# A change to a kernel

A Trainium2 kernel in Tile. Each change is traced through the code before it is run; then its result is given, and at the end why.

## The inputs

From the reference program:

~~~python
D_MODEL = 1024
BATCH = 1
SEQ = 2048
DEPTH = 1
DEC_BATCH = 8
DEC_SEQ = 1
PAST_LEN = 512
PAGE_SIZE = 128
D_MIX = D_MODEL
D_ATT = D_MIX // 2
D_CHK = D_MIX - D_ATT
HEAD_DIM = 64
N_HEADS = D_ATT // HEAD_DIM
CHUNK = 128
CH_GROUP = 128
N_GROUPS = D_CHK // CH_GROUP
Q_BLOCK = 128
EPS = 1e-6
SCALE = HEAD_DIM ** -0.5
SPLIT_IDX = (D_ATT, 2 * D_ATT, 3 * D_ATT, 3 * D_ATT + N_HEADS, 4 * D_ATT + N_HEADS,
             4 * D_ATT + N_HEADS + D_CHK, 4 * D_ATT + N_HEADS + 2 * D_CHK)
D_IN = 4 * D_ATT + N_HEADS + 3 * D_CHK
kernel_name = 'hymba_fox_chunk_gmlp_decode_step'
_drawn_inputs = setup_inputs
def setup_inputs(seed: int = 0) -> dict:
    key = jax.random.key(seed)
    ks = jax.random.split(key, 16)
    f32 = jnp.float32
    n_pages = PAST_LEN // PAGE_SIZE
    n_used = DEC_BATCH * n_pages
    n_phys = n_used + (n_used + 3) // 4
    nrm = jax.random.normal
    x_prompt = nrm(ks[0], (BATCH, SEQ, D_MODEL), f32)
    x_sample = nrm(ks[1], (DEC_BATCH, DEC_SEQ, D_MODEL), f32)
    cache_k = nrm(ks[2], (DEPTH, n_phys, PAGE_SIZE, N_HEADS, HEAD_DIM), f32)
    cache_v = nrm(ks[3], (DEPTH, n_phys, PAGE_SIZE, N_HEADS, HEAD_DIM), f32)
    cache_logf = jax.nn.log_sigmoid(3.0 + nrm(ks[4], (DEPTH, n_phys, PAGE_SIZE, N_HEADS), f32))
    page_table = jax.random.permutation(ks[5], n_phys)[:n_used].reshape(DEC_BATCH, n_pages).astype(jnp.int32)
    g_norm = 1.0 + 0.02 * nrm(ks[6], (DEPTH, D_MODEL), f32)
    w_in = nrm(ks[7], (DEPTH, D_MODEL, D_IN), f32) * D_MODEL ** -0.5
    b_f = 3.0 + 0.5 * nrm(ks[8], (DEPTH, N_HEADS), f32)
    g_q = 1.0 + 0.02 * nrm(ks[9], (DEPTH, HEAD_DIM), f32)
    g_k = 1.0 + 0.02 * nrm(ks[10], (DEPTH, HEAD_DIM), f32)
    g_v = 1.0 + 0.02 * nrm(ks[11], (DEPTH, D_CHK), f32)
    w_s = nrm(ks[12], (DEPTH, N_GROUPS, CHUNK, CHUNK), f32) * CHUNK ** -0.5
    b_s = 1.0 + 0.1 * nrm(ks[13], (DEPTH, N_GROUPS, CHUNK), f32)
    w_out = nrm(ks[14], (DEPTH, D_MIX, D_MODEL), f32) * D_MIX ** -0.5
    return {'x_prompt': x_prompt, 'x_sample': x_sample, 'cache_k': cache_k, 'cache_v': cache_v,
            'cache_logf': cache_logf, 'page_table': page_table, 'g_norm': g_norm, 'w_in': w_in,
            'b_f': b_f, 'g_q': g_q, 'g_k': g_k, 'g_v': g_v, 'w_s': w_s, 'b_s': b_s, 'w_out': w_out}
def setup_inputs(seed=0):
    import zlib
    import numpy as np
    out = dict(_drawn_inputs(seed))
    spreads = {}
    factors = {'cache_logf': 3.08, 'g_norm': 2.721, 'g_q': 25.047, 'g_v': 7.463}
    for name, (base, spread) in spreads.items():
        noise = np.random.default_rng([zlib.crc32(name.encode()), seed]).standard_normal(out[name].shape)
        drawn = base * np.exp(spread * noise) if base else spread * noise
        out[name] = __import__('jax').numpy.asarray(drawn.astype(out[name].dtype))
    for name, factor in factors.items():
        out[name] = (out[name] * factor).astype(out[name].dtype)
    return out
~~~

## The kernel

This version passes the check below. Parts that the changes do not touch are left out, as marked.

~~~python
from contextlib import ExitStack
import concourse.bass as bass
import concourse.tile as tile
from concourse import bass_utils, mybir
from concourse.masks import make_identity
from concourse._compat import with_exitstack
F32 = mybir.dt.float32
F32R = mybir.dt.float32r
BF16 = mybir.dt.bfloat16
I32 = mybir.dt.int32
AF = mybir.ActivationFunctionType
ALU = mybir.AluOpType
AX = mybir.AxisListType
PSUM = bass.MemoryType.PSUM
DRAM = bass.MemoryType.DRAM
P = 128
SEQ = 2048
D = 1024
KT = D // P
NT = SEQ // P
NH = 8
HD = 64
NG = 4
EPS = 1e-6
SCALE = HD ** -0.5
BIG = 1e30
DB = 8
NPG = 4
D_IN = 3592
OQ, OK, OV, OF = 0, 512, 1024, 1536
OZA, OU, OGV, OZC = 1544, 2056, 2568, 3080
NCP = 2
FILL = 0.38
LAG = 4600.0
AVLAG = 3
NPAIR = 5
WK = 10
FGAP = 1800.0
NSC = 2
NTP = 3
NAV = 2
KB0 = (0, 4, 12, 24)
QCS = (0, 1, 2, 3)
POOLSUM = (0, 1, 2, 3)
AHEAD = 0.6
QLEAD = 4
PRE = 1.2
DEC = (3300, 10000, 5000, 18000)
DSTART = 3
OAHEAD = 2
KORDER = (4, 5, 6, 7, 0, 1, 2, 3)
WOENG = ('act',)
OFIRST = 2
PAIRS = (14,)
TLAG = 1300.0
TLAG0 = 1300.0
ACLAG = 4000.0
@with_exitstack
def hymba_step(ctx, tc, x_prompt, x_sample, cache_k, cache_v, cache_logf, page_table, g_norm, w_in,
               b_f, g_q, g_k, g_v, w_s, b_s, w_out,
               y_prompt, y_sample, k_prompt, v_prompt, logf_prompt,
               k_sample, v_sample, logf_sample, gv_sample):
    nc = tc.nc
    n_phys = cache_k.shape[1]
    x = x_prompt[0]
    xs = x_sample.rearrange("b s d -> (b s) d")
    w = w_in[0]
    wo = w_out[0]
    y = y_prompt[0]
    ys = y_sample.rearrange("b s d -> (b s) d")
    k_out = k_prompt[0, 0].rearrange("s h d -> s (h d)")
    v_out = v_prompt[0, 0].rearrange("s h d -> s (h d)")
    lf_out = logf_prompt[0, 0]
    ks_out = k_sample[0].rearrange("b s h d -> (b s) (h d)")
    vs_out = v_sample[0].rearrange("b s h d -> (b s) (h d)")
    lfs_out = logf_sample[0].rearrange("b s h -> (b s) h")
    gvs_out = gv_sample[0].rearrange("b s g c -> (b s) (g c)")
    ck = cache_k[0].rearrange("n p h d -> n p (h d)")
    cv = cache_v[0].rearrange("n p h d -> n p (h d)")
    clf = cache_logf[0]
    const = ctx.enter_context(tc.tile_pool(name="const", bufs=1))
    big = ctx.enter_context(tc.tile_pool(name="big", bufs=16))
    med = ctx.enter_context(tc.tile_pool(name="med", bufs=11))
    wk = ctx.enter_context(tc.tile_pool(name="wk", bufs=WK))
    sm = ctx.enter_context(tc.tile_pool(name="sm", bufs=12))
    dr = ctx.enter_context(tc.tile_pool(name="dr", bufs=1, space=DRAM))
    cnt = [0]
    def tname(t):
        cnt[0] += 1
        return f"{t}_{cnt[0]}"
    def s8(dt=F32, t="s8"):
        return big.tile([P, 2048], dt, tag="s8", name=tname(t))
    def s4(dt=F32, t="s4"):
        return med.tile([P, D], dt, tag="s4", name=tname(t))
    def raw2():
        return med.tile([P, 512], F32, tag="raw", bufs=3, name=tname("raw"))
    def s2(dt=F32, t="s2"):
        return wk.tile([P, 512], dt, tag="t2", name=tname(t))
    def small(n):
        return sm.tile([P, 8], F32, tag="sm", name=tname("sm"))[:, :n]
    pool_of = {}
    def bank(tag, n=512):
        pool, bufs = pool_of[tag]
        return pool.tile([P, n], F32, tag=tag, bufs=bufs, name=tname(tag))
    class Pe:
        clock = 0.0
        waiting = []
        given = 0
        decode, steps = 1e12, None
    def pe(ns):
        Pe.clock += ns
    def later(ns, fn):
        Pe.given += 1
        Pe.waiting.append((Pe.clock + ns, Pe.given, fn))
        Pe.waiting.sort(key=lambda w_: w_[:2])
    def pump(all_=False):
        while Pe.waiting and (all_ or Pe.waiting[0][0] <= Pe.clock):
            Pe.waiting.pop(0)[2]()
        if not all_ and Pe.clock >= Pe.decode:
            Pe.decode = Pe.clock + (next(Pe.steps, None) or 1e12)
    def mm(out, lhsT, rhs, start, stop, ns):
        nc.tensor.matmul(out, lhsT, rhs, start=start, stop=stop)
        pe(ns)
    def transpose(out, in_, idn):
        nc.tensor.transpose(out, in_, idn)
        pe(109)
    ctx.enter_context(tc.manual_schedule(engines={mybir.EngineType.PE}))
    ident = const.tile([P, P], F32, name="ident")
    make_identity(nc, ident)
    identb = const.tile([P, P], BF16, name="identb")
    nc.vector.tensor_copy(identb, ident)
    maskf = s2(t="maskf")[:, :P]
    nc.gpsimd.memset(maskf, 0.0)
    nc.gpsimd.affine_select(maskf, maskf, pattern=[[-1, P]], compare_op=ALU.is_ge, fill=BIG,
                            base=0, channel_multiplier=1)
    maskb = const.tile([P, 2, P], BF16, name="maskb")
    nc.vector.tensor_copy(maskb[:, 0], maskf)
    maskg = s2(t="maskg")[:, :P]
    nc.gpsimd.memset(maskg, 0.0)
    nc.gpsimd.affine_select(maskg, maskg, pattern=[[1, P]], compare_op=ALU.is_ge, fill=BIG,
                            base=0, channel_multiplier=-1)
    nc.vector.tensor_copy(maskb[:, 1], maskg)
    mhalf = const.tile([P, 8], F32, name="mhalf")
    nc.gpsimd.memset(mhalf, -0.5)
    zero1 = const.tile([P, 1], F32, name="zero1")
    nc.gpsimd.memset(zero1, 0.0)
    pt_sb = const.tile([1, DB * NPG], I32, name="pt_sb")
    gT = const.tile([P, KT], F32, name="gT")
    nc.scalar.dma_start(gT, g_norm[0].rearrange("(k p) -> p k", p=P), allow_slow_non_contiguous=True)
    gqk = const.tile([P, 2, HD], F32, name="gqk")
    bfb = const.tile([P, NH], F32, name="bfb")
    gvT = const.tile([P, NG], F32, name="gvT")
    bsb = const.tile([P, NG, P], F32, name="bsb")
    w00 = const.tile([DB, NG], F32, name="w00")
    fz_all = const.tile([P, NT, NH], F32, name="fz_all")
    last = const.tile([NH, 4], F32, name="last")
    kbias = const.tile([P, NH, 40], F32, name="kbias")
    qref = const.tile([P, NH, 4], F32, name="qref")
    wst = s4(F32R, "wst").rearrange("s (g t) -> s g t", g=NG)
    hTs = const.tile([P, KT, 40], F32R, name="hTs")
    qk_hi = dr.tile([2 * 512, SEQ], F32, name="qk_hi")
    qk_lo = dr.tile([2 * 512, SEQ], F32, name="qk_lo")
    v_st = dr.tile([SEQ, NH, P], F32, name="v_st")
    mixT = dr.tile([512, SEQ], F32, name="mixT")
    mT = dr.tile([512, SEQ], F32, name="mT")
    zT = dr.tile([512, SEQ], F32, name="zT")
    aT = dr.tile([2, 512, SEQ], F32, name="aT")
    cT = dr.tile([NH, SEQ], F32, name="cT")
    rT = dr.tile([NH, SEQ], F32, name="rT")
    p_s = dr.tile([DB, D_IN], F32, name="p_s")
    q_s = dr.tile([DB, 512], F32, name="q_s")
    kept = dr.tile([P, 512], F32, name="kept")
    ones_d = dr.tile([2, SEQ], F32, name="ones_d")
    mrow = dr.tile([NH, 2, SEQ], F32, name="mrow")
    lastd = dr.tile([NH, 4], F32, name="lastd")
    tiny = dr.tile([3, DB, NH], F32, name="tiny")
    def rstd_of(ss, n, rows, inv_n):
        r = small(n)[:rows]
        nc.gpsimd.tensor_scalar(r, ss, inv_n, EPS, op0=ALU.mult, op1=ALU.add)
        nc.gpsimd.tensor_tensor(r, r, mhalf[:rows, :n], op=ALU.pow)
        return r
    def split(hi, lo, src, eng):
        if eng == "act":
            nc.scalar.copy(hi, src)
        elif eng == "dve":
            nc.vector.tensor_copy(hi, src)
        else:
            nc.gpsimd.tensor_scalar(hi, src, 1.0, 0.0, op0=ALU.mult, op1=ALU.add)
        nc.vector.tensor_tensor(lo, src, hi.bitcast(F32), op=ALU.subtract)
    def split_weights(hi, lo, src, g, eng):
        if eng == "act":
            nc.scalar.activation(hi, src, AF.Copy, scale=g)
        else:
            nc.gpsimd.tensor_scalar(hi, src, g, 0.0, op0=ALU.mult, op1=ALU.add)
        nc.vector.scalar_tensor_tensor(lo, src, g, hi.bitcast(F32), op0=ALU.mult, op1=ALU.subtract)
    def log_sigmoid(out, z, rows, n, take):
        a, b, c, e = (take(n)[:rows] for _ in range(4))
        nc.vector.tensor_scalar(a, z, -1.0, None, op0=ALU.mult)
        nc.vector.tensor_tensor(a, a, z, op=ALU.min)
        nc.scalar.activation(e, a, AF.Exp, bias=zero1[:rows])
        nc.vector.tensor_scalar(b, e, 2.0, None, op0=ALU.add)
        nc.vector.reciprocal(b, b)
        nc.vector.tensor_tensor(b, b, e, op=ALU.mult)
        nc.vector.tensor_tensor(a, b, b, op=ALU.mult)
        nc.vector.tensor_scalar(c, a, 1.0 / 17.0, None, op0=ALU.mult)
        for k in range(15, 1, -2):
            nc.vector.scalar_tensor_tensor(c, c, 1.0 / k, a, op0=ALU.add, op1=ALU.mult)
        nc.vector.tensor_scalar(b, b, 2.0, None, op0=ALU.mult)
        nc.vector.scalar_tensor_tensor(c, c, 1.0, b, op0=ALU.add, op1=ALU.mult)
        nc.vector.scalar_tensor_tensor(out, z, 0.0, c, op0=ALU.min, op1=ALU.subtract)
    def load_unit(segs, raws=None):
        n = sum(m for _, m in segs)
        out = []
        for k in range(KT):
            if k % 2 == 0:
                hi, lo = (s4(F32R, t)[:, :2 * n].rearrange("p (k f) -> p k f", k=2) for t in ("wh", "wl"))
            raw = (raws[k] if raws else raw2())[:, :n]
            c0 = 0
            for (o, m) in segs:
                nc.sync.dma_start(raw[:, c0:c0 + m], w[k * P:(k + 1) * P, o:o + m])
                c0 += m
            split_weights(hi[:, k % 2], lo[:, k % 2], raw, gT[:, k:k + 1], "pool" if k % 2 else "act")
            out.append((hi[:, k % 2], lo[:, k % 2]))
        return out
    hT = []
    def norm_tile(xa, xv, rows=P):
        nc.sync.dma_start(xv, xa)
        junk = wk.tile([P, D], BF16, tag="t2", name=tname("junk"))[:rows]
        ss = small(1)[:rows]
        nc.scalar.activation(junk, xv, AF.Square, bias=zero1[:rows], accum_out=ss)
        r = rstd_of(ss, 1, rows, 1.0 / D)
        nc.vector.tensor_scalar(xv, xv, r, None, op0=ALU.mult)
        return xv
    xpair = {}
    def norm_prompt(i):
        if i < NT - 4:
            if i % 2 == 0:
                xpair[i // 2] = s8(t="xp")
            xv = xpair[i // 2][:, (i % 2) * D:(i % 2 + 1) * D]
        else:
            xv = s4(t="xt")
        return norm_tile(x[i * P:(i + 1) * P], xv)
    def turn_tile(i, hv):
        c, j = i // 4, i % 4
        if j == 0:
            hT.append([tuple(s8(F32R, t).rearrange("p (k t) -> p k t", k=4) for t in ("hh", "hl"))
                       for _ in range(2)])
        for b in range(2):
            hi, lo = hT[c][b]
            pt = bank("tp")
            for k in range(4):
                kk = 4 * b + k
                transpose(pt[:, k * P:(k + 1) * P], hv[:, kk * P:(kk + 1) * P], ident)
            p3 = pt.rearrange("p (k t) -> p k t", k=4)
            sl = (slice(None), slice(None), slice(j * P, (j + 1) * P))
            split(hi[sl], lo[sl], p3, "act")
    def turn_sample(hv):
        pt = bank("tp")
        for k in range(KT):
            transpose(pt[:, k * DB:(k + 1) * DB], hv[:, k * P:(k + 1) * P], ident[:DB, :DB])
        p3 = pt[:, :KT * DB].rearrange("p (k t) -> p k t", k=KT)
        nc.vector.memset(hTs.bitcast(F32), 0.0)
        split(hTs[:, :, 0:DB], hTs[:, :, 32:32 + DB], p3, "act")
    def together(*gens):
        gens = list(gens)
        while gens:
            for g in list(gens):
                if next(g, None) is None:
                    gens.remove(g)
                else:
                    pump()
    def tok_products(unit, n, i):
        t = slice((i % 4) * P, (i % 4 + 1) * P)
        po = bank("acc")
        for k in range(KT):
            wh, wl = unit[k]
            hi, lo = (a[:, k % 4, t] for a in hT[i // 4][k // 4])
            mm(po[:, :n], hi, wh, k == 0, False, n * 0.422)
            mm(po[:, :n], hi, wl, False, False, n * 0.422)
            mm(po[:, :n], lo, wh, False, k == KT - 1, n * 0.422)
            yield 1
        return po
    def sample_products(unit, n, segs):
        po = bank("acc")
        for k in range(KT):
            wh, wl = unit[k]
            mm(po[:40, :n], hTs[:, k], wh, k == 0, False, n * 0.422)
            mm(po[:40, :n], hTs[:, k], wl, False, k == KT - 1, n * 0.422)
            yield 1
        t = s2()
        nc.scalar.copy(t[:DB, :n], po[32:32 + DB, :n])
        nc.vector.tensor_tensor(t[:DB, :n], t[:DB, :n], po[:DB, :n], op=ALU.add)
        c0 = 0
        for (o, m) in segs:
            nc.gpsimd.dma_start(p_s[:, o:o + m], t[:DB, c0:c0 + m])
            c0 += m
    def normed(src, n, width, rows=P):
        sq = s2(t="sq")[:rows, :n * width]
        nc.scalar.activation(sq, src, AF.Square, bias=zero1[:rows])
        ss = small(n)[:rows]
        nc.vector.tensor_reduce(ss, sq.rearrange("p (n d) -> p n d", n=n), axis=AX.X, op=ALU.add)
        r = rstd_of(ss, n, rows, 1.0 / width)
        o = s2(t="nrm")[:rows]
        ov = o[:, :n * width].rearrange("p (n d) -> p n d", n=n)
        nc.vector.tensor_tensor(ov, src.rearrange("p (n d) -> p n d", n=n),
                                r.unsqueeze(2).to_broadcast([rows, n, width]), op=ALU.mult)
        return o, ov
    def mul_g(ov, a, b, gap, width, rows=P):
        nc.vector.tensor_tensor(ov[:, a:b], ov[:, a:b], gap.unsqueeze(1).to_broadcast([rows, b - a, width]),
                                op=ALU.mult)
    def qkv_tile(u, unit, i):
        po = yield from tok_products(unit, 392 if u == 3 else 384, i)
        t0 = i * P
        hs = list(range(6 * u, 6 * u + 6))
        nq = len([h for h in hs if h < 8])
        nk = len([h for h in hs if 8 <= h < 16])
        nv = len([h for h in hs if h >= 16])
        m = nq + nk
        if m:
            o, ov = normed(po[:, :m * HD], m, HD)
            if nq:
                mul_g(ov, 0, nq, gqk[:, 0], HD)
            if nk:
                mul_g(ov, nq, m, gqk[:, 1], HD)
                h0 = hs[nq] - 8
                nc.sync.dma_start(k_out[t0:t0 + P, h0 * HD:(h0 + nk) * HD], o[:, nq * HD:m * HD])
            cols = m * HD
            f0 = hs[0] * HD
            def turn():
                pt = bank("tp")
                for j in range(m // 2):
                    transpose(pt[:, j * P:(j + 1) * P], o[:, j * P:(j + 1) * P], ident)
                hi, lo = s2(F32R, "qkh")[:, :cols], s2(F32R, "qkl")[:, :cols]
                split(hi, lo, pt[:, :cols], "act")
                for src, dst in ((hi, qk_hi), (lo, qk_lo)):
                    nc.sync.dma_start(dst[f0:f0 + cols, t0:t0 + P].rearrange("(j p) t -> p j t", p=P),
                                      src.rearrange("p (j t) -> p j t", t=P).bitcast(F32))
            later(LAG, turn)
        if nv:
            c0 = m * HD
            h0 = hs[m] - 16
            vo = s2(t="vo")
            nc.scalar.copy(vo[:, :nv * HD], po[:, c0:c0 + nv * HD])
            nc.sync.dma_start(v_out[t0:t0 + P, h0 * HD:(h0 + nv) * HD], vo[:, :nv * HD])
            for a in range(0, nv, 4):
                b = min(nv, a + 4)
                sv = s2(F32R, "vs")[:, :(b - a) * P].rearrange("p (n e) -> p n e", e=P)
                pv = po[:, c0 + a * HD:c0 + b * HD].rearrange("p (n d) -> p n d", d=HD)
                split(sv[:, :, :HD], sv[:, :, HD:], pv, "act")
                nc.sync.dma_start(v_st[t0:t0 + P, h0 + a:h0 + b], sv.bitcast(F32))
        if u == 3:
            nc.vector.tensor_tensor(fz_all[:, i], po[:, 384:392], bfb, op=ALU.add)
    def gv_tile(unit, i):
        po = yield from tok_products(unit, 512, i)
        o, ov = normed(po, NG, P)
        hi, lo = s2(F32R, "gvh"), s2(F32R, "gvl")
        split(hi, lo, o, "act")
        def mix():
            mx = s2(t="mx")
            mx3 = mx.rearrange("c (g t) -> c g t", g=NG)
            for b in range(2):
                pm = bank("pm").rearrange("c (g t) -> c g t", g=2)
                for g2 in range(2):
                    g = 2 * b + g2
                    mm(pm[:, g2], hi[:, g * P:(g + 1) * P], wst[:, g], True, False, 109)
                    mm(pm[:, g2], lo[:, g * P:(g + 1) * P], wst[:, g], False, True, 109)
                for g2 in range(2):
                    g = 2 * b + g2
                    nc.vector.scalar_tensor_tensor(mx3[:, g], pm[:, g2, :P], gvT[:, g:g + 1], bsb[:, g],
                                                   op0=ALU.mult, op1=ALU.add)
                    nc.vector.scalar_tensor_tensor(mx3[:, g], pm[:, g2, P:], gvT[:, g:g + 1], mx3[:, g],
                                                   op0=ALU.mult, op1=ALU.add)
            nc.sync.dma_start(mixT[:, i * P:(i + 1) * P].rearrange("(g c) t -> c g t", c=P), mx3)
        later(LAG, mix)
    def feat_steps(po, unit, f0, cp):
        for k in range(KT):
            wh, wl = unit[k]
            a, b = wh[:, f0:f0 + P], wl[:, f0:f0 + P]
            hi, lo = (t[:, k % 4] for t in hT[cp][k // 4])
            mm(po, a, hi, k == 0, False, 216)
            mm(po, a, lo, False, False, 216)
            mm(po, b, hi, False, k == KT - 1, 216)
            yield 648
    def twice_silu(po):
        th, sz = s2(t="th"), s2(t="sz")
        nc.scalar.activation(th, po, AF.Tanh, bias=zero1, scale=0.5)
        nc.vector.scalar_tensor_tensor(sz, th, 1.0, po, op0=ALU.add, op1=ALU.mult)
        return sz
    def cols_of(t, f, cp):
        return t[f * P:(f + 1) * P, cp * 512:(cp + 1) * 512]
    def u_steps(unit, f0, f, cp, tag, mx):
        nc.sync.dma_start(mx, cols_of(mixT, f, cp))
        po = bank(tag)
        yield from feat_steps(po, unit, f0, cp)
        nc.vector.scalar_tensor_tensor(mx, mx, 0.5, po, op0=ALU.mult, op1=ALU.mult)
    def zc_steps(unit, f0, f, cp, tag, mx):
        po = bank(tag)
        yield from feat_steps(po, unit, f0, cp)
        sz = twice_silu(po)
        nc.gpsimd.tensor_tensor(mx, mx, sz, op=ALU.mult)
        nc.sync.dma_start(cols_of(mT, f, cp), mx)
    def za_steps(unit, f0, f, cp, tag):
        po = bank(tag)
        yield from feat_steps(po, unit, f0, cp)
        nc.sync.dma_start(cols_of(zT, f, cp), twice_silu(po))
    def gates():
        css = []
        on = s2(t="on")[:8]
        nc.vector.memset(on, 1.0)
        nc.sync.dma_start(ones_d.rearrange("r (n t) -> (r n) t", n=4), on)
        ones8 = s2(t="ones8")[:NH]
        nc.vector.memset(ones8, 1.0)
        lf = s2(t="lf")[:, :NT * NH]
        log_sigmoid(lf, fz_all.rearrange("p n h -> p (n h)"), P, NT * NH, lambda n: s2(t="lsig")[:, :n])
        lf3 = lf.rearrange("p (n h) -> p n h", h=NH)
        nc.sync.dma_start(lf_out.rearrange("(n p) h -> p n h", p=P), lf3, allow_slow_non_contiguous=True)
        def turn():
            for b in range(4):
                pt = bank("tp")
                for j in range(4):
                    transpose(pt[:NH, j * P:(j + 1) * P], lf3[:, 4 * b + j], ident)
                lT, cs = s2(t="lT")[:NH], s2(t="cs")[:NH]
                nc.scalar.copy(lT, pt[:NH])
                nc.vector.tensor_tensor_scan(cs, ones8, lT, 0.0 if b == 0 else last[:, b - 1:b],
                                             op0=ALU.mult, op1=ALU.add)
                nc.vector.tensor_copy(last[:, b:b + 1], cs[:, 511:512])
                nc.sync.dma_start(cT[:, b * 512:(b + 1) * 512], cs)
                css.append(cs)
            later(8000, turn_back)
        def turn_back():
            nc.sync.dma_start(lastd, last)
            nc.vector.memset(qref, 0.0)
            nc.sync.dma_start(qref[:, :, 1:4], lastd[:, 0:3].partition_broadcast(P),
                              allow_slow_non_contiguous=True)
            pt = bank("tp")
            for n in range(NT):
                transpose(pt[:, n * NH:(n + 1) * NH], css[n // 4][:, (n % 4) * P:(n % 4 + 1) * P], ident[:NH, :NH])
            cK = pt[:, :NT * NH].rearrange("p (n h) -> p h n", h=NH)
            for c in range(4):
                o, n = KB0[c], 4 * c + 4
                nc.vector.tensor_tensor(kbias[:, :, o:o + n], qref[:, :, c:c + 1].to_broadcast([P, NH, n]),
                                        cK[:, :, :n], op=ALU.subtract)
        later(8000, turn)
    B = DB
    BH = DB * NH
    am_s = dr.tile([B, D], F32, name="am_s")
    z_s = dr.tile([B, 512], F32, name="z_s")
    o_s = dr.tile([B, 512], F32, name="o_s")
    def silu2(z):
        th = s2(t="th")[:B]
        nc.scalar.activation(th, z, AF.Tanh, bias=zero1[:B], scale=0.5)
        nc.vector.scalar_tensor_tensor(th, th, 1.0, z, op0=ALU.add, op1=ALU.mult)
        return th
    def from_ps(o, n=512):
        t = s2(t="ps")[:B, :n]
        nc.sync.dma_start(t, p_s[:, o:o + n])
        return t
    def decode_gate():
        gvn, _ = normed(from_ps(OGV), NG, P, rows=B)
        gvb = s2(t="gvb")[:B]
        nc.sync.dma_start(gvb, g_v[0].partition_broadcast(B))
        nc.vector.tensor_tensor(gvn, gvn, gvb, op=ALU.mult)
        nc.sync.dma_start(gvs_out, gvn)
        m2 = s2(t="m2")[:B]
        m3 = m2.rearrange("p (g c) -> p g c", g=NG)
# ... lines 466 to 495 left out
    def page_loads(b, gs, jobs):
        prev = dmas.pop(0)
        for g in gs:
            at = pt_sb[0:1, b * NPG + g:b * NPG + g + 1]
            with (tc.issue_after(prev.ins) if prev is not None else ExitStack()):
                reg = nc.sync.value_load(at, min_val=0, max_val=n_phys - 1)
            for src, dst in jobs:
                ins = nc.sync.dma_start(dst(g), src[bass.ds(reg, 1)].rearrange("o p f -> (o p) f"))
        dmas.append(ins)
    def gates_and_scores(t):
        return (t[:, i * NPG * BH:(i + 1) * NPG * BH].rearrange("p (n m) -> p n m", n=NPG) for i in range(2))
    def decode_scores():
        keep = s2(t="keep")
        lfp, sc = gates_and_scores(keep)
        for b in range(B):
# ... lines 511 to 513 left out
            for g in range(NPG):
                kb = s2(t="kb")
                page_loads(b, (g,), [(ck, lambda g: kb), (clf, lambda g: lfp[:, g, hs])])
                nc.gpsimd.tensor_tensor(kb, kb, qb, op=ALU.mult)
                nc.vector.tensor_reduce(sc[:, g, hs], kb.rearrange("p (n d) -> p n d", n=NH), axis=AX.X, op=ALU.add)
                yield DEC[0]
        nc.sync.dma_start(kept, keep)
    def decode_attention():
# ... lines 522 to 557 left out
        onef, oner = keep[:, 768:776], const.tile([P, 8], F32R, name="oner")
        nc.vector.memset(onef, 1.0)
        nc.vector.tensor_copy(oner, onef)
        for b in range(B):
            hs = slice(b * NH, (b + 1) * NH)
            vb = s8(t="vb").rearrange("p (g f) -> p g f", g=NPG)
            page_loads(b, range(NPG), [(cv, lambda g: vb[:, g])])
            v4 = vb.rearrange("p g (n d) -> p g n d", n=NH)
            nc.vector.tensor_tensor(v4, v4, prT[:, :, hs].unsqueeze(3).to_broadcast([P, NPG, NH, HD]), op=ALU.mult)
# ... lines 567 to 571 left out
            def summed(b=b, hi=hi, lo=lo):
                po = bank("tp")
                mm(po[:8], oner, hi, True, False, 216)
                mm(po[:8], oner, lo, False, True, 216)
                t = s2(t="ob")[:1]
                nc.scalar.copy(t, po[:1])
                nc.sync.dma_start(o_s[b:b + 1], t)
            later(DEC[3], summed)
            yield DEC[2]
    def decode_out():
# ... lines 582 to 618 left out
    def fill_weights(o):
        hi, lo = (s4(F32R, t).rearrange("p (k f) -> p k f", k=KT) for t in ("fh", "fl"))
        for half in range(2):
            raw = raw2().rearrange("p (k f) -> p k f", k=4)
            nc.sync.dma_start(raw, w[half * 512:(half + 1) * 512, o:o + P].rearrange("(k p) f -> p k f", p=P))
            for k in range(4):
                kk = 4 * half + k
                nc.gpsimd.tensor_scalar(raw[:, k], raw[:, k], gT[:, kk:kk + 1], 0.0, op0=ALU.mult, op1=ALU.add)
            sl = slice(4 * half, 4 * half + 4)
            nc.gpsimd.tensor_scalar(hi[:, sl], raw, 1.0, 0.0, op0=ALU.mult, op1=ALU.add)
            nc.gpsimd.tensor_tensor(lo[:, sl], raw, hi[:, sl].bitcast(F32), op=ALU.subtract)
        return [(hi[:, k], lo[:, k]) for k in range(KT)]
    def filler():
# ... lines 632 to 634 left out
        for n, (o, f) in enumerate(jobs):
            unit = nxt
            if n + 1 < len(jobs):
                nxt = fill_weights(jobs[n + 1][0])
            for cp in range(NCP, 4):
                if n % 3 == 0:
                    yield from za_steps(unit, 0, f, cp, "fl")
                elif n % 3 == 1:
                    mxs[cp] = s2(t="mxu")
                    yield from u_steps(unit, 0, f, cp, "fl", mxs[cp])
                else:
                    yield from zc_steps(unit, 0, f, cp, "fl", mxs.pop(cp))
                yield 0
    def fillers():
        yield from filler()
        while "k2" not in heads.get(NH - 1, {}):
            yield -1
        load_out_weights()
        yield from out_tiles()
    fgen = fillers()
    debt, hold = [0.0], [0.0]
    def fill(ns):
        debt[0] += ns
        while debt[0] > 0 and Pe.clock >= hold[0]:
            got = next(fgen, None)
            if got is None or got < 0:
                debt[0] = 0.0
                return
            if got == 0:
                hold[0] = Pe.clock + FGAP
            debt[0] -= got
    def load_keys(h):
        k1, nb = s8(F32R, "k1"), s8(t="nb")
        b = 512 + h * HD
        nc.sync.dma_start(k1[:HD].bitcast(F32), qk_hi[b:b + HD])
        nc.sync.dma_start(k1[HD:].bitcast(F32), qk_lo[b:b + HD])
        nc.sync.dma_start(nb, cT[h].partition_broadcast(P))
        return dict(h=h, k1=k1, nb=nb)
    def load_values(hd):
        k2, vst = s8(F32R, "k2"), s8(F32R, "vst")
        h = hd["h"]
        b = 512 + h * HD
        nc.sync.dma_start(k2[:HD].bitcast(F32), qk_hi[b:b + HD])
        nc.sync.dma_start(k2[HD:HD + 2].bitcast(F32), ones_d)
        v3 = vst.rearrange("p (n e) -> p n e", e=P)
        nc.sync.dma_start(v3.bitcast(F32), v_st[:, h].rearrange("(n p) e -> p n e", p=P))
        hd.update(k2=k2, vst=v3)
    def pieces(nk):
        n = (nk + 511) // 512
        if nk % n == 0 and (nk // n) % 2 == 0 and nk // n >= 256:
            return [(a * (nk // n), nk // n) for a in range(n)]
        return [(a * 512, min(512, nk - a * 512)) for a in range(n)]
    def load_queries(h, c):
        while (h, c) not in shifted:
            if next(mgen, None) is None:
                pump(all_=True)
        t = s4(F32R, "q2")
        a, cs = h * HD, slice(c * 512, (c + 1) * 512)
        nc.sync.dma_start(t[:HD, :512].bitcast(F32), qk_hi[a:a + HD, cs])
        nc.sync.dma_start(t[HD:, :512].bitcast(F32), qk_hi[a:a + HD, cs])
        nc.sync.dma_start(t[:HD, 512:].bitcast(F32), qk_lo[a:a + HD, cs])
        nc.sync.dma_start(t[HD:HD + 2, 512:].bitcast(F32), mrow[h, :, cs])
        return t
    def load_hi(h, c):
        t = s4(F32R, "q1")
        a, cs = h * HD, slice(c * 1024, (c + 1) * 1024)
        nc.sync.dma_start(t[:HD].bitcast(F32), qk_hi[a:a + HD, cs])
        nc.sync.dma_start(t[HD:].bitcast(F32), qk_hi[a:a + HD, cs])
        return t
    def maxima(hd):
        h = hd["h"]
        mn = sm.tile([P, NT], F32, tag="mn", bufs=2, name=tname("mn"))
        nxt = load_hi(h, 0)
        for c in range(2):
# ... lines 709 to 711 left out
            for i in range(8 * c, 8 * c + 8):
                part = small(4)
                cut = pieces((i + 1) * P)
                for n, (c0, m) in enumerate(cut):
                    sp = bank("tp")[:, :m]
                    end = n == len(cut) - 1
                    mm(sp, q[:, (i % 8) * P:(i % 8 + 1) * P], hd["k1"][:, c0:c0 + m], True, not end, max(m, 256) * 0.422)
                    if end:
                        mm(sp[:, m - P:], identb, maskb[:, 0], False, True, 56)
                    nc.vector.tensor_tensor_reduce(out=sp, in0=sp, in1=hd["nb"][:, c0:c0 + m], scale=1.0,
                                                   scalar=(3.0e38 if n == 0 else part[:, n - 1:n]),
# ... lines 723 to 728 left out
    def shifts(h, c, mn):
        mx = sm.tile([P, 2, 4], F32R, tag="mx", bufs=2, name=tname("mx"))
# ... lines 731 to 734 left out
        nc.vector.tensor_tensor(mx[:, 1], md, mx[:, 0].bitcast(F32), op=ALU.subtract)
        def turn():
            shifted.add((h, c))
            pt = bank("tp")
            transpose(pt[:8, :P], mx.rearrange("p r n -> p (r n)").bitcast(F32), ident)
            t = s2(t="mt")[:8, :P]
            nc.scalar.copy(t, pt[:8, :P])
            for r in range(2):
                nc.sync.dma_start(mrow[h, r, c * 512:(c + 1) * 512].rearrange("(n p) -> n p", p=P), t[4 * r:4 * r + 4])
        later(1500, turn)
    avq = []
    def run_av(keep):
        while len(avq) > keep:
            avq.pop(0)()
    due = {}
    nt = [0]
    qload = {}
    def flush(slot, fn=None):
        if slot in due and fn in (None, due[slot]):
            due.pop(slot)()
    def values(hd):
        h = hd["h"]
        for at, c in enumerate(QCS):
            q = qload.pop((h, c))
            acc = accs[at % 2]
            st = {}
            for kt in range(4 * c + 4):
# ... lines 762 to 768 left out
                ks = slice(kt * P, (kt + 1) * P)
                mm(sp[:, n0:], hd["k1"][:, ks], q[:, n0:512], True, False, ns)
                if kt >= 4 * c:
                    mm(sp[:, n0:n0 + P], identb, maskb[:, 1], False, False, 56)
                mm(sp[:, n0:], hd["k2"][:HD + 2, ks], q[:HD + 2, 512 + n0:], False, True, ns)
                if kt == 0:
                    flush(at % 2)
# ... lines 776 to 783 left out
                def step(kt=kt, hi=hi, lo=lo, n0=n0, ns=ns, acc=acc, c=c, st=st, at=at):
# ... lines 785 to 789 left out
                    if fin:
# ... lines 791 to 795 left out
                        def add_up():
# ... lines 797 to 802 left out
                            def done():
                                pt = bank("tp")
                                transpose(pt[:4, :P], rs, ident)
                                t = s2(t="rt")[:4, :P]
                                nc.scalar.copy(t, pt[:4, :P])
                                nc.sync.dma_start(rT[h, c * 512:(c + 1) * 512].rearrange("(n p) -> n p", p=P), t)
                                if h == NH - 1:
                                    finished[0] += 1
                                    for i in range(OFIRST if finished[0] == 1 else 0):
                                        prepare(i)
                            later(2000, done)
                        due[at % 2] = add_up
                        later(ACLAG, lambda: flush(at % 2, add_up))
                avq.append(step)
                c0 = Pe.clock
                run_av(AVLAG)
                yield 2 * ns + Pe.clock - c0
    MT = 17408 * 0.422
    VT = 17408 * 0.422 * 4
    heads = {}
    def all_maxima():
        for h in range(NH):
            yield from maxima(heads[h])
            if h + 1 < NH:
                load_values(heads[h + 1])
    wo_hl = []
    def load_out_weights():
        wo_hl.extend((t[:, :D], t[:, D:]) for t in [s8(F32R, "wo") for _ in range(KT)])
        for b in range(2):
            for k in KORDER:
                hi, lo = (t[:, b * 512:(b + 1) * 512] for t in wo_hl[k])
                raw = raw2()
                nc.sync.dma_start(raw, wo[k * P:(k + 1) * P, b * 512:(b + 1) * 512])
                split(hi, lo, raw, WOENG[k % len(WOENG)])
    def rows_of(t, t0):
        return t[:, t0:t0 + P].rearrange("(k p) t -> p k t", p=P)
# ... lines 839 to 856 left out
        split(hi[:, :4], lo[:, :4], a4, "act")
        return hi, lo
    def out_products(i, hi, lo, tags):
        xy = s4(t="xy")
        nc.sync.dma_start(xy, x[i * P:(i + 1) * P])
        for f in range(2):
            fs = slice(f * 512, (f + 1) * 512)
            po = bank(tags[f])
            for n, k in enumerate(KORDER):
                wh, wl = wo_hl[k]
                mm(po, hi[:, k], wh[:, fs], n == 0, False, 216)
                mm(po, hi[:, k], wl[:, fs], False, False, 216)
                mm(po, lo[:, k], wh[:, fs], False, n == KT - 1, 216)
                yield 648
            nc.vector.tensor_tensor(xy[:, fs], xy[:, fs], po, op=ALU.add)
        nc.sync.dma_start(y[i * P:(i + 1) * P], xy)
    finished = [0]
    ins = {}
    def prepare(i):
        if i < NT and i not in ins and finished[0] > i // 4:
            ins[i] = out_inputs(i)
    last_phase = [False]
    def out_tiles():
        am = gs = None
        for i in range(NT):
            prepare(i)
            while i not in ins :
                yield -1
                prepare(i)
            for n in range(1, OAHEAD + 1):
                prepare(i + n)
            if i == DSTART:
                Pe.decode, Pe.steps = Pe.clock, decode_attention()
                decode_gate()
            if i == 13:
                for _ in Pe.steps:
                    pass
                pump(all_=True)
                am = decode_out()
            if i == 14:
                gs = out_sample(am)
                next(gs)
            yield from out_products(i, *ins.pop(i), ("sc", "av") if last_phase[0] else ("fl", "fl"))
            if i == 14:
                next(gs, None)
    mgen = all_maxima()
    SEGS = [[(0, 384)], [(384, 384)], [(768, 384)], [(1152, 392)],
            [(OGV, 512)], [(OU, 256), (OZC, 256)], [(OU + 256, 256), (OZC + 256, 256)], [(OZA, 512)]]
    WID = [sum(m for _, m in s) for s in SEGS]
    order = [3, 0, 1, 2, 4, 5, 6, 7]
    with ExitStack() as p1:
        psa = p1.enter_context(tc.tile_pool(name="psa", bufs=2, space=PSUM, reuse_waits="tile"))
        pool_of.update(acc=(psa, 4), tp=(psa, 2), pm=(psa, 2))
        normd = {0: norm_prompt(0)}
        raws = [s8(t="wraw") for _ in range(2)]
        units = {order[0]: load_unit(SEGS[order[0]], [raws[k // 4][:, (k % 4) * 512:(k % 4 + 1) * 512]
                                                      for k in range(KT)])}
        normd[1] = norm_prompt(1)
        nc.sync.dma_start(pt_sb, page_table.rearrange("b n -> (b n)").unsqueeze(0))
        nc.sync.dma_start(gqk[:, 0], g_q[0].partition_broadcast(P))
        nc.sync.dma_start(gqk[:, 1], g_k[0].partition_broadcast(P))
        nc.vector.tensor_scalar(gqk[:, 0], gqk[:, 0], -SCALE, None, op0=ALU.mult)
        nc.sync.dma_start(bfb, b_f[0].partition_broadcast(P))
        nc.sync.dma_start(gvT, g_v[0].rearrange("(g c) -> c g", g=NG), allow_slow_non_contiguous=True)
        nc.sync.dma_start(bsb.rearrange("p g t -> p (g t)"),
                            b_s[0].rearrange("g t -> (g t)").partition_broadcast(P))
        nc.sync.dma_start(w00, w_s[0][:, 0, 0].partition_broadcast(DB), allow_slow_non_contiguous=True)
        wsr = s2(t="wsr")
        wsr3 = wsr.rearrange("t (g s) -> t g s", g=NG)
        nc.gpsimd.dma_start(wsr3, w_s[0].rearrange("g t s -> t g s"))
        nc.gpsimd.affine_select(wsr3, wsr3, pattern=[[0, NG], [-1, P]], compare_op=ALU.is_ge, fill=0.0,
                                base=0, channel_multiplier=1)
        def mix_weights():
            wsp = bank("tp")
            for g in range(NG):
                transpose(wsp[:, g * P:(g + 1) * P], wsr[:, g * P:(g + 1) * P], ident)
            wsp3 = wsp.rearrange("s (g t) -> s g t", g=NG)
            split(wst[:, :, :P], wst[:, :, P:], wsp3, "act")
        for pos, u in enumerate(order):
            unit = units.pop(u)
            nxt = order[pos + 1] if pos + 1 < len(order) else None
            group = []
            if u <= 4:
                for i in range(NT):
                    if pos == 0:
                        if i == 0:
                            turn_tile(0, normd.pop(0))
                        if i + 2 < NT:
                            normd[i + 2] = norm_prompt(i + 2)
                        elif i + 2 == NT:
                            normd["s"] = norm_tile(xs, s4(t="xt")[:DB], DB)
                        if i + 1 < NT:
                            later(TLAG if i else TLAG0, lambda i=i: turn_tile(i + 1, normd.pop(i + 1)))
                        else:
                            turn_sample(normd.pop("s"))
                        if i == 3:
                            mix_weights()
                    group.append(qkv_tile(u, unit, i) if u <= 3 else gv_tile(unit, i))
                    if i == NT - 1:
                        group.append(sample_products(unit, WID[u], SEGS[u]))
                    if i not in (PAIRS if pos else (NT - 2,)):
                        together(*group)
                        group = []
                    if i == (NT - 2 if pos == 0 else 7):
                        units[nxt] = load_unit(SEGS[nxt])
                if u == 3:
                    gates()
            else:
                for cp in range(NCP):
                    for f in range(2):
                        if u < 7:
                            mx = s2(t="mxu")
                            of = 2 * (u - 5) + f
                            group = [u_steps(unit, f * P, of, cp, "acc", mx),
                                     zc_steps(unit, 256 + f * P, of, cp, "acc", mx)]
                        else:
                            group = [za_steps(unit, g * P, g, cp, "acc") for g in (2 * f, 2 * f + 1)]
                        if cp == NCP - 1 and f == 1:
                            group.append(sample_products(unit, WID[u], SEGS[u]))
                        together(*group)
                    if u == 5 and cp == 0:
                        decode_qk()
                        Pe.decode, Pe.steps = Pe.clock + 10000, decode_scores()
                    if u == 7 and cp == 0:
                        heads[0] = load_keys(0)
                        load_values(heads[0])
                    if cp == 0 and nxt is not None:
                        units[nxt] = load_unit(SEGS[nxt])
        for _ in Pe.steps:
            pass
        pump(all_=True)
    psb = ctx.enter_context(tc.tile_pool(name="psb", bufs=1, space=PSUM, reuse_waits="tile"))
    pool_of.update(sc=(psb, NSC), tp=(psb, NTP), av=(psb, NAV), fl=(psb, 1))
    aux = s8(F32R, "aux")
    ring = [aux[:, :D], aux[:, D:]] + [s4(F32R, "pair") for _ in range(NPAIR - 2)]
    accs = [s2(t="acc") for _ in range(2)]
    mdone = 0.0
    while mdone < AHEAD * MT:
        c = next(mgen)
        mdone += c
        fill(c * PRE)
        pump()
    qload[0, QCS[0]] = load_queries(0, QCS[0])
    for h in range(NH):
        if h + 1 < NH:
            heads[h + 1] = load_keys(h + 1)
        vdone = 0.0
        for c in values(heads[h]):
            vdone += c
            fill(c * FILL)
            pump()
            while mdone / MT < min(h + vdone / VT + AHEAD, NH):
                m = next(mgen, None)
                if m is None:
                    mdone = NH * MT
                    break
                mdone += m
                fill(m * FILL)
                pump()
    run_av(0)
    pump(all_=True)
    hold[0] = 0.0
    last_phase[0] = True
    for _ in fgen:
        pump()
_INS = ['x_prompt', 'x_sample', 'cache_k', 'cache_v', 'cache_logf', 'page_table', 'g_norm', 'w_in',
        'b_f', 'g_q', 'g_k', 'g_v', 'w_s', 'b_s', 'w_out']
_OUTS = [((1, 2048, 1024), 'float32'), ((8, 1, 1024), 'float32'), ((1, 1, 2048, 8, 64), 'float32'),
         ((1, 1, 2048, 8, 64), 'float32'), ((1, 1, 2048, 8), 'float32'), ((1, 8, 1, 8, 64), 'float32'),
         ((1, 8, 1, 8, 64), 'float32'), ((1, 8, 1, 8), 'float32'), ((1, 8, 1, 4, 128), 'float32')]
def kernel(**inputs):
    import numpy as _np
    import concourse.bacc as _bacc
    import concourse.tile as _tile
    from concourse import mybir as _mybir
    from concourse.bass_utils import run_bass_kernel_spmd as _run
    nc = _bacc.Bacc("TRN2", target_bir_lowering=False, num_devices=1)
    arrays, args = {}, []
    for name in _INS:
        a = _np.ascontiguousarray(inputs[name])
        arrays[f"in_{name}_dram"] = a
        args.append(nc.dram_tensor(f"in_{name}_dram", a.shape, _mybir.dt.from_np(a.dtype), kind="ExternalInput").ap())
    for i, (shape, dtype) in enumerate(_OUTS):
        dt = _mybir.dt.from_np(_np.dtype(dtype))
        args.append(nc.dram_tensor(f"out_{i}_dram", shape, dt, kind="ExternalOutput").ap())
    with _tile.TileContext(nc, schedule_with_timeline_sim=True) as tc:
        hymba_step(tc, *args)
    r = _run(nc, [arrays], core_ids=[0])
    return tuple(r.results[0][f"out_{i}_dram"] for i in range(len(_OUTS)))
~~~

## The check

Each version is built for the chip and then run in the instruction-level simulator with its race detector on. The run must end, and the outputs must be finite and agree with the reference within bounds. A version can fail by a data race, a semaphore race, a deadlock, NaN or inf, wrong values, a read of memory that it has not written, or a refusal by the build. The simulator fills memory that was never written with NaN and refuses most reads of bytes that still belong to an earlier tile. Tile gives a tile its slot at its first write; tiles of one tag take their slots in the order in which the code first writes them, while other ready work may be reordered; a deadlock over slots is found when the kernel is built. The race detector takes semaphore waits and drains, with what follows from them, as order. Queue order serves between TensorE's matmuls and transposes, except in the row-tile case below; on another engine it does not order a compute instruction's write after an earlier compute instruction's read, whatever the distance. It also counts as data races, when nothing orders them, two engines on one PSUM bank and 32-partition quadrant, reads included; two matmuls from different row tiles of one tiling mode into one bank and quadrant; and two Pool instructions in which different Q7 cores both read or both write the same 16 partitions, the cores being counted from each operand's start partition. A wait on an engine's compute instruction covers its earlier compute instructions. Most reads of SBUF or PSUM bytes last written under another tensor's name are refused, padding included.

## Change 1, to the kernel above

~~~diff
--- before.py
+++ after.py
@@ -52,6 +52,9 @@
 WOENG = ('act',)
 OFIRST = 2
 PAIRS = (14,)
+SLAG = 500.0
+ROUNDS = 3
+LAG2 = [0.0] * 14 + [1000.0, 3500.0]
 TLAG = 1300.0
 TLAG0 = 1300.0
 ACLAG = 4000.0
@@ -263,6 +266,10 @@
         split(hTs[:, :, 0:DB], hTs[:, :, 32:32 + DB], p3, "act")
     def together(*gens):
         gens = list(gens)
+        for r in range(ROUNDS * (len(gens) == 3)):
+            for g in gens[:2]:
+                next(g)
+                pump()
         while gens:
             for g in list(gens):
                 if next(g, None) is None:
@@ -335,7 +342,7 @@
                 for src, dst in ((hi, qk_hi), (lo, qk_lo)):
                     nc.sync.dma_start(dst[f0:f0 + cols, t0:t0 + P].rearrange("(j p) t -> p j t", p=P),
                                       src.rearrange("p (j t) -> p j t", t=P).bitcast(F32))
-            later(LAG, turn)
+            later(LAG + LAG2[i], turn)
         if nv:
             c0 = m * HD
             h0 = hs[m] - 16
@@ -371,7 +378,7 @@
                     nc.vector.scalar_tensor_tensor(mx3[:, g], pm[:, g2, P:], gvT[:, g:g + 1], mx3[:, g],
                                                    op0=ALU.mult, op1=ALU.add)
             nc.sync.dma_start(mixT[:, i * P:(i + 1) * P].rearrange("(g c) t -> c g t", c=P), mx3)
-        later(LAG, mix)
+        later(LAG + LAG2[i], mix)
     def feat_steps(po, unit, f0, cp):
         for k in range(KT):
             wh, wl = unit[k]
@@ -945,10 +952,13 @@
                             normd[i + 2] = norm_prompt(i + 2)
                         elif i + 2 == NT:
                             normd["s"] = norm_tile(xs, s4(t="xt")[:DB], DB)
-                        if i + 1 < NT:
+                        if i + 1 == NT - 1:
+                            pump(all_=True)
+                            turn_tile(i + 1, normd.pop(i + 1))
+                        elif i + 1 < NT:
                             later(TLAG if i else TLAG0, lambda i=i: turn_tile(i + 1, normd.pop(i + 1)))
                         else:
-                            turn_sample(normd.pop("s"))
+                            later(SLAG, lambda: turn_sample(normd.pop("s")))
                         if i == 3:
                             mix_weights()
                     group.append(qkv_tile(u, unit, i) if u <= 3 else gv_tile(unit, i))
~~~

### Trace

1. The diff, hunk by hunk.
 - Constants: `SLAG = 500.0`, `ROUNDS = 3`, `LAG2` with 14 zeros then 1000 and 3500, so 16 entries.
 - `together`: with exactly three generators, the first two get three extra steps before the round robin. This touches the order of TensorE work and "acc" banks.
 - `qkv_tile`: `turn` is delayed by `LAG + LAG2[i]`. It holds `o` (tag t2) and uses a "tp" bank plus two t2 tiles.
 - `gv_tile`: `mix` is delayed the same way. It holds `hi`, `lo` (t2) and uses two "pm" banks and one t2 tile.
 - First unit: `turn_tile(15)` is issued at once at i = 14 after `pump(all_=True)`; `turn_sample` moves to `later(SLAG, ...)`. Touched: hT[3], hTs, "tp" banks, s4 tiles.

2. Indices. `LAG2[i]` has i from 0 to 15 and the list has 16 entries. Tiles 0 to 13 keep 4600; tile 14 gets 5600 and tile 15 gets 8100. All the values are floats added to `Pe.clock`. No index runs out.

3. `next(g)` without a default in `together`: can it raise StopIteration? `tok_products` yields 8 times, `feat_steps` 8 times. Three groups of three exist: tile 14, tile 15 and sample; `u_steps`, `zc_steps` and sample; two `za_steps` and sample. Each of the first two members takes three of its eight yields in the rounds. Nothing is exhausted there. In the loop, step 9 of each (the tail) falls in iteration 6, and the sample ends in iteration 9.

4. Does the order between `u_steps` and `zc_steps` survive? The tail of the former writes `mx` by `nc.vector.scalar_tensor_tensor(mx, mx, 0.5, po, ...)`; the tail of the latter multiplies `mx`. Both start together and advance equally, `u_steps` first, so its tail is traced first in iteration 6. The data flow is as it was.

5. Is hTs written before the sample's matmuls? At i = 15 `later(SLAG, ...)` is due at C + 500. Then `together` runs with three generators. First `next(g)`: tile 14, u = 3, n = 392, three matmuls of 165.4, so 496.3; `pump` finds 496.3 < 500 and does nothing. Second `next(g)`: tile 15, clock C + 992.5; `pump` runs `turn_sample`. It memsets hTs, splits into columns 0:8 and 32:40. The sample generator first reads `hTs[:, k]` after all three rounds. The write is therefore traced ahead of the read, and Tile supplies the semaphores. Without the rounds the order would also hold, since the sample is third in the list. `normd.pop("s")` runs once, and `normd["s"]` was set at i = 14, where i + 2 == NT.

6. `turn_sample` now runs between open accumulation groups of tiles 14 and 15. Does a transpose disturb them? It writes `bank("tp")`, a different PSUM tile from `bank("acc")`. The skill page on PSUM puts the clearing of `has_written` at the bank and the quadrants written, so groups in other banks keep their partial sums. Two acc banks are open, and with the sample three of the four. No conflict there.

7. Tile 15. At i = 13, `normd[15] = norm_prompt(15)`. `turn_tile(14)` was queued at i = 13 with lag 1300 and popped while tile 13 ran 8 × 496 = 3970 ns. At i = 14 `pump(all_=True)` therefore meets an essentially empty queue: unit 3 has heads 18 to 23, `m` is 0, so no `turn` was queued. Even a leftover `turn_tile(14)` would simply run first. `turn_tile(15)` then has j = 3, and hT[3] was appended at tile 12. It fills columns 384:512 before any matmul of tile 15 is traced. The `elif` keeps tiles 1 to 14 on the old route, and `else` is i = 15 only. `pump(all_=True)` skips the decode branch, which is at 1e12 then anyway.

8. Tag s4 has 11 slots. At i = 14: eight weight tiles of unit 3, `wst`, the xt of tile 15 and the xt of the sample make 11. `load_unit(SEGS[nxt])` at i = 14 asks for more. What frees them? `turn_tile(15)` is already on TensorE and needs none of the new weights; `turn_sample` and the matmuls of tiles 14, 15 and the sample follow on TensorE and also need none. Their ends release the xt tiles and the old weights. The sample's xt is first written after tile 14's xt was turned at i = 13. No cycle forms over s4.

9. Tag t2 has 10 slots. Do longer lags pin too many? Only tiles whose reader is a deferred TensorE instruction matter; sq, vo, sv and the sample's t drain by themselves.
 Unit 0 into unit 1: the tails of tiles 14 and 15 fall at about T. The sample's steps take about 972 more, tile 0 of the next unit 3889, so its tail is at T + 4860. `turn` 14 comes at T + 5600, `turn` 15 at T + 8100, and `turn` 0 at about T + 9460. The pins are o14, o15, o0, and then qkh and qkl. Listing every tile since T gives sq14, o14, sq15, o15, t, sq0, o0, qkh, qkl: nine even with nothing released.
 Unit 2 into unit 4: a gv tile takes 8 × 648 = 5185, so o15 coexists with gvh0 and gvl0. That is three pins, with room to spare.

10. End of unit 4. Pins: hi14, lo14, hi15, lo15. The next group is `u_steps` with `zc_steps` at 1296 per round, ending about T + 11300. It holds `mxu` from its start. `mix` 14 runs near T + 6000 and takes one `mx`; `mix` 15 near T + 8600. The greatest number that cannot drain is four plus `mxu` plus `mx`, six of ten. th and sz come after both mixes.

11. Who reads what the late `mix` writes? `mixT` columns 1792:2048 belong to cp = 3. `u_steps` in this phase uses cp 0 and 1, columns 0:1024. The fillers start at `NCP` = 2, after `pump(all_=True)`. Likewise qk_hi and qk_lo columns of tiles 14 and 15 are first read by `load_keys(0)` in unit 7, far beyond 8100 ns. The DRAM writes are traced first.

12. `gates()` after unit 3: all of fz_all is written, because `together` returns only after both tails. It queues its `turn` 8000 later with no new pins beside it, since unit 3 queues no deferred turns and tiles 0 to 13 keep the old lag. Its four css tiles meet at most a couple of `o` tiles, as before the change.

13. Later phases: decode_qk is left out, and so are parts of decode_scores. At u = 5 the decode starts after cp = 0, whereas the mixes were done by about T + 9000. The third-generator rounds in cp = 1 only move the sample's products later; its p_s columns (OU and OZC) are written before the phase ends. What the unseen decode lines hold in t2 is not guessed at.

14. Weighing. No race is visible: each moved instruction is still traced after its producers and before its consumers. The riskiest new access is the sample's read of hTs after the deferred `turn_sample`, closed by the `pump()` inside the ROUNDS loop at C + 992 > C + 500. Next is the t2 pinning, closed by the count of steps 9 and 10. The remaining doubt is slot behaviour around the unprinted decode code. The version is expected to pass.

Verdict before the run: it passes the check (chance of passing: 90 in 100).

### Result

The version passed the check.

## Why change 1 passed

A near version read memory that it had not written, or went out of bounds:

~~~text
RuntimeError: Attempt to read data for sbuf tensor hh_147_903 (id: 132) accessed memory that's potentially conflicting with
  - xp_47_333 (line 94, id: 61)
~~~

From that version to this one:

~~~diff
--- before.py
+++ after.py
@@ -53,5 +53,6 @@
 OFIRST = 2
 PAIRS = (14,)
-SLAG = 2000.0
+SLAG = 500.0
+ROUNDS = 3
 LAG2 = [0.0] * 14 + [1000.0, 3500.0]
 TLAG = 1300.0
@@ -266,5 +267,5 @@
     def together(*gens):
         gens = list(gens)
-        for r in range(2 * (len(gens) == 3)):
+        for r in range(ROUNDS * (len(gens) == 3)):
             for g in gens[:2]:
                 next(g)
@@ -952,5 +953,8 @@
                         elif i + 2 == NT:
                             normd["s"] = norm_tile(xs, s4(t="xt")[:DB], DB)
-                        if i + 1 < NT:
+                        if i + 1 == NT - 1:
+                            pump(all_=True)
+                            turn_tile(i + 1, normd.pop(i + 1))
+                        elif i + 1 < NT:
                             later(TLAG if i else TLAG0, lambda i=i: turn_tile(i + 1, normd.pop(i + 1)))
                         else:
~~~

The weak point is tile 15's slice of `hT[3]`, columns 384:512. In the first unit tiles 14 and 15 share one group, so tile 15's first products come after a single step of tile 14.

In the before-kernel `turn_tile(15)` was queued with a lag of 1300, and the immediate `turn_sample` added 8 × 109 = 872 to `Pe.clock`. Tile 14's first step added 3 × 392 × 0.422 = 496.3, which made 1368.3, so `pump()` issued the turn before tile 15's first read.

Deferring `turn_sample` takes the 872 away. In the near version the clock stood at 496.3, below 1300, and tile 15's products were traced before the split that writes those columns. The message fits: `hh_147_903` shares tag "s8" with `xp_47_333`, and the read met bytes of the earlier tile. The message does not name the reader, but counting the `tname` calls in the printed code makes `hh_147` the first hi tile of `hT[3]`, whose unwritten columns tile 15's first product is the first to read.

Here the direct `turn_tile(i + 1, normd.pop(i + 1))`, called after `pump(all_=True)`, writes the slice before the group starts. The simulator's rule decides the case: it refuses most reads of bytes that still belong to an earlier tile, a matmul's among them.

On a chip. No chip run of this version is shown, and a pass in the simulator leaves that open.

The trace in hindsight. Step 7 decided it: `turn_tile(15)` is traced before any product of tile 15. It did not see that the direct call replaces the lost 872, and step 14 ranked hTs first instead.

Two steps are false. Step 9, "Listing every tile since T ... nine": that covers only up to `turn` 14; the qkh and qkl of `turn` 15 make eleven, and the sq and o of tile 1, whose tail falls near T + 9400, make thirteen before `turn` 0. Its count of three pins stands. Step 10, "ending about T + 11300": 1296 + 8 × 1296 = 11664, and the two mixes add 2 × 872 more; the pin count does not change.

The pass settles the doubt of steps 13 and 14 about the left-out decode lines for this build.

To carry over. When a change defers work whose cost advances a clock that releases other queued work, recompute for each queued producer whether it is still issued before its first reader, above all where two tiles share one group.
